# A change to a kernel

A Trainium2 kernel in Tile for eight cores. Each change is traced through the code before it is run; then its result is given, and at the end why.

## The inputs

From the reference program:

~~~python
D_MODEL = 1024
BATCH = 1
SEQ = 512
DEPTH = 1
N_ATTN_HEADS = 8
HEAD_DIM = 64
ATTN_WIDTH = N_ATTN_HEADS * HEAD_DIM
N_CONV_GROUPS = 8
CONV_GROUP_DIM = 64
CONV_WIDTH = N_CONV_GROUPS * CONV_GROUP_DIM
CONV_KSIZE = 3
D_FF = 2816
Q_BLOCK = 128
N_SUBLAYERS = 3
N_MOD = 3
EPS = 1e-6
FFN_RES_WEIGHT = 0.5
MIX_IN_WIDTH = 3 * CONV_WIDTH + 3 * ATTN_WIDTH + 2 * D_MODEL
CHUNK = 64
PLE_DIM = 256
GMLP_GROUPS = 8
GMLP_GROUP_DIM = 128
GMLP_WIDTH = GMLP_GROUPS * GMLP_GROUP_DIM
GMLP_BLOCK = 128
FOX_HEADS = 16
FOX_HEAD_DIM = 64
FOX_WIDTH = FOX_HEADS * FOX_HEAD_DIM
CONV_WIDTH_2 = 3
N_BRANCH = 2
IN_COLS = 2 * GMLP_WIDTH + 3 * FOX_WIDTH + FOX_HEADS + N_BRANCH * D_MODEL
_drawn_inputs = setup_float32
def setup_float32(seed=0):
    out = dict(first_inputs(seed))
    for name, value in second_inputs(seed + 1).items():
        if name != "x":
            out[name + "_2"] = value
    return out
def setup_float32(seed=0):
    import zlib
    import numpy as np
    out = dict(_drawn_inputs(seed))
    spreads = {}
    factors = {'norm1_g': 8.0,
     'norm2_g': 6.278,
     'b_merge': 8.0,
     'norm3_g': 45.82,
     'norm_mix_g_2': 4.313,
     'gmlp_ln_g_2': 8.0,
     'gmlp_ln_b_2': 8.0,
     'norm_ffn_g_2': 12.215,
     'conv_b_2': 12.459,
     'norm_ple_g_2': 200.0,
     'norm_final_g_2': 22.534,
     'gmlp_b_s_2': 3.014,
     'p_2': 8.0,
     'w_ple_2': 8.0,
     'w_ple_gate_2': 8.0}
    for name, (base, spread) in spreads.items():
        noise = np.random.default_rng([zlib.crc32(name.encode()), seed]).standard_normal(out[name].shape)
        drawn = base * np.exp(spread * noise) if base else spread * noise
        out[name] = __import__('jax').numpy.asarray(drawn.astype(out[name].dtype))
    for name, factor in factors.items():
        out[name] = (out[name] * factor).astype(out[name].dtype)
    return out
def setup_inputs():
    return {k: jnp.asarray(v).astype(jnp.bfloat16) for k, v in setup_float32(0).items()}
~~~

## The kernel

This version passes the check below. Parts that the changes do not touch are left out, as marked.

~~~python
import contextlib
import random
import einops
import numpy as np
from concourse import mybir
import concourse.bass as bass
from concourse.masks import make_identity
BF = mybir.dt.bfloat16
F32 = mybir.dt.float32
I32 = mybir.dt.int32
FH = mybir.dt.float16
HS = 2.0 ** -8
PS = 2.0 ** -6
GS = 2.0 ** -6
# ... lines 15 to 18 left out
D = 1024
FF = 2816
FL = 352
# ... lines 22 to 30 left out
NC = 4
CT = 128
LT = 16
GW = 736
JS = ((0, 128), (1, 128), (2, 96))
ALL = ("core_a", "core_b", "hbm")
def input_shard_spec():
    return {
# ... lines 39 to 49 left out
        "gmlp_ln_g_2": (None, ALL),
        "gmlp_ln_b_2": (None, ALL),
        "b_f_2": (None, ALL),
        "conv_w": (None, None, ALL),
        "w_ada": (None, ALL, None),
# ... lines 55 to 58 left out
def kernel(tc, ins, outs):
    nc = tc.nc
    with (
        tc.sbuf_pool(name="w", bufs=1) as wp,
        tc.sbuf_pool(name="a", bufs=2) as ap,
        tc.psum_pool(name="ps", bufs=1) as pp,
    ):
        with tc.manual_schedule():
            body(tc, nc, ins, outs[0], wp, ap, pp)
def body(tc, nc, ins, out, wp, ap, pp):
    PACE = 0.5
    TICK = 3413.0
    BIASES = (2000.0, 3000.0, 4000.0, 5000.0, 6000.0, 8000.0)
    TRIES = 36
    GROUP = 3
# ... lines 74 to 81 stand in the diff
    ops = []
    vts = []
    cur = [0]
    def real_tile(pool, shape, dt, name, tag, n):
        uid[0] += 1
        nm = f"{name}_{uid[0]}"
        if tag is None:
            return pool.tile(shape, dt, name=nm)
        return pool.tile(shape, dt, name=nm, tag=f"{tag}_{n}", bufs=1)
    class VT:
        def __init__(self, pool, shape, dt, name, tag, real=None, slot=None, ready=0.0):
# ... lines 93 to 96 left out
            self.psum = pool is pp
# ... lines 98 to 100 left out
    class View:
# ... lines 102 to 108 left out
        def rearrange(self, p, **k):
            return self._n("rearrange", (p,), k, einops.rearrange(self.sh, p, **k))
        def unsqueeze(self, d):
            return self._n("unsqueeze", (d,), {}, np.expand_dims(self.sh, d))
        def to_broadcast(self, shp):
            return self._n("to_broadcast", (shp,), {}, np.broadcast_to(self.sh, shp))
# ... lines 115 to 138 left out
    def wt(shape, dt=BF, name="w", tag=None, bufs=1):
        if tag:
            SLOTS.setdefault(tag, bufs)
        return make(wp, shape, dt, name, tag)
    def at(shape, dt=BF, tag="t", bufs=2):
        SLOTS.setdefault(tag, bufs)
        return make(ap, shape, dt, tag, tag)
    def mm_ps(shape=(128, 2, 256), dt=F32):
        return make(pp, shape, dt, "mm", "mm")
    def s_ps(shape, dt=F32):
        return make(pp, shape, dt, "sm", "mm")
# ... lines 150 to 155 left out
    def add(eng, fn, reads, writes, cost, lat, func=None):
        o = Op()
        o.eng, o.fn, o.cost, o.lat, o.func, o.i = eng, fn, cost, lat, func, len(ops)
        o.alt = None
        o.cfg = None
        o.xfer = None
        o.deps = set()
        o.chunk = cur[0]
        o.vts = []
        for v in reads + writes:
            if v.vt not in o.vts:
                o.vts.append(v.vt)
        for v in reads:
            o.deps.update(i for sh, i in v.vt.wr if overlap(v.vt, sh, v.sh))
        for v in writes:
            o.deps.update(i for sh, i in v.vt.wr if overlap(v.vt, sh, v.sh))
            o.deps.update(i for sh, i in v.vt.rd if overlap(v.vt, sh, v.sh))
        for v in writes:
            same = lambda sh: sh.shape == v.sh.shape and sh.strides == v.sh.strides and sh.__array_interface__["data"] == v.sh.__array_interface__["data"]
            v.vt.wr = [(sh, i) for sh, i in v.vt.wr if not same(sh)]
            v.vt.rd = [(sh, i) for sh, i in v.vt.rd if not same(sh)]
            v.vt.wr.append((v.sh, o.i))
        for v in reads:
            v.vt.rd.append((v.sh, o.i))
        o.deps.discard(o.i)
        for t in o.vts:
            t.users += 1
        ops.append(o)
        return o
# ... lines 185 to 213 left out
    class Eng:
        def __init__(self, key, real):
            self.key, self.real = key, real
        def __getattr__(self, name):
            def call(*args, **kw):
# ... lines 219 to 229 left out
                def fn():
# ... lines 231 to 233 left out
                    if name == "dma_start" and outs_ and last_pe[0] is not None:
                        tc.add_manual_dep(r.ins, last_pe[0].ins.name, SYNC, reason="pace")
# ... lines 236 to 256 left out
    def flex(out, in_, scale=None, bias=None):
        if not rec[0]:
            return S.activation(out, in_, ACT.Copy, scale=1.0 if scale is None else scale)
        def fa():
            if bias is not None:
                return nc.scalar.activation(res(out), res(in_), ACT.Identity, scale=res(scale), bias=res(bias))
            return nc.scalar.activation(res(out), res(in_), ACT.Copy, scale=1.0 if scale is None else res(scale))
        def fv():
            if bias is not None:
                return nc.vector.tensor_scalar(out=res(out), in0=res(in_), scalar1=res(scale), scalar2=res(bias), op0=ALU.mult, op1=ALU.add)
            if scale is None:
                return nc.vector.tensor_copy(res(out), res(in_))
            return nc.vector.tensor_scalar_mul(res(out), res(in_), res(scale))
        rd = [v for v in (in_, scale, bias) if isinstance(v, View)]
        o = add("DVE", None, rd, [out], 0.0, 0.0)
        o.alt = {"Act": (fa, 93 + 0.75 * out.n + (150 if isinstance(scale, View) else 0)),
                 "DVE": (fv, 68 + 1.04 * out.n * (1.0 if in_.vt.psum else 0.5))}
        o.cost, o.lat = o.alt["DVE"][1], 140.0
        return o
    def flexp(name, **kw):
        if not rec[0]:
            return getattr(nc.vector, name)(**kw)
        def on(e_):
            return lambda: getattr(e_, name)(**{k_: res(x) for k_, x in kw.items()})
        rd = [v for k_, v in kw.items() if isinstance(v, View) and k_ != "out"]
        n = kw["out"].n
        o = add("DVE", None, rd, [kw["out"]], 0.0, 0.0)
        one = name in ("tensor_scalar", "tensor_copy")
        o.alt = {"DVE": (on(nc.vector), 68 + (0.52 if one else 1.04) * n), "Pool": (on(nc.gpsimd), 80 + (1.1 if one else 2.35) * n)}
        o.cost, o.lat = o.alt["DVE"][1], 150.0
        return o
    V, S, P, SY, PE = Eng("DVE", nc.vector), Eng("Act", nc.scalar), Eng("Pool", nc.gpsimd), Eng("SP", nc.sync), Eng("PE", nc.tensor)
    last_pe = [None]
    def mm(*a, **k):
        return PE.matmul(*a, **k)
# ... lines 292 to 296 left out
    def finish():
# ... lines 298 to 314 left out
        def simulate(prio):
# ... lines 316 to 321 left out
            last = {}
# ... lines 323 to 449 left out
        for k in range(TRIES):
# ... lines 451 to 455 left out
            if r[0] is not None and (best is None or r[0] < best[0]):
# ... lines 457 to 459 left out
        end, order, alive, groups = best
        def realize(t):
            if t.real is None:
# ... lines 463 to 465 left out
        for i, s, e in order:
            o = ops[i]
            if o.xfer:
# ... lines 469 to 479 left out
                inc = cc.remote_dma_broadcast_einops(res(dst if out_ is None else out_), res(src), remote_sem=cc.sems[k], **kw)
                cc.wait_inc(cc.sems[k], inc, acquire=[res(dst)])
                k += 1
                left.remove(i)
                if not left:
                    blk.__exit__(None, None, None)
                continue
            for t in o.vts:
                realize(t)
            o.ins = o.alt[e][0]() if o.alt else o.fn()
    cc1 = wt([128, 1], BF, "cc1")
    S.dma_start(out=cc1[:], in_=ins["c"][0, :].unsqueeze(1))
    dum = wt([128, 1], F32, "dum")
    V.memset(dum[:], 0.0)
    S.activation(dum[:], dum[:], ACT.Silu)
# ... lines 495 to 509 stand in the diff
    ident = wt([128, 128], BF, "ident")
    make_identity(nc, ident[:])
    W = {}
    def piece(name, cost, fn, last=False, first=None):
        fn()
    def alloc(key, mk):
        if key not in W:
            W[key] = mk()
        return W[key]
    gate = {}
    def gated(q, i, key):
        if i in gate.get(key, {}):
            tc.add_manual_dep(q.ins, gate[key][i].ins.name, SYNC, reason="pace")
        return q
    def q_gu(key, name):
        src = ins[name]
        kk = 4 if key == "gu1" else 2
        def mk():
            w = wt([128, 8, GW], BF, "gu", "gu", 2)
# ... lines 529 to 535 stand in the diff
                                    in_=src[0, hk * kk * 128:(hk + 1) * kk * 128, bass.ds(pid * FL + half * FF, FL)].rearrange("(k p) c -> p k c", p=128)), i, key)
            piece(key, 272 * kk, fn, i == 16 // kk - 1)
    def q_dn(key, name):
        src = ins[name]
        for j, n in JS:
            for hf in range(2):
                def fn(j=j, n=n, hf=hf):
                    w = alloc(key, lambda: wt([128, 3, D], BF, "dn", "dn", 2))
                    return SY.dma_start(out=w[0:n, j, hf * 512:(hf + 1) * 512], in_=src[0, j * 128:j * 128 + n, hf * 512:(hf + 1) * 512])
                piece(key, 400, fn, j == 2 and hf == 1)
    def q_cols(key, mk, parts):
        for i, (lo, n, name, off) in enumerate(parts):
            hs = 4 if n > 64 else 2 if n > 2 else 1
            for hf in range(hs):
                kk = 8 // hs
                def fn(lo=lo, n=n, name=name, off=off, hf=hf, kk=kk):
                    w = alloc(key, mk)
                    return SY.dma_start(out=w[:, hf * kk:(hf + 1) * kk, lo:lo + n],
                                        in_=ins[name][0, hf * kk * 128:(hf + 1) * kk * 128, bass.ds(pid * n + off, n)].rearrange("(k p) c -> p k c", p=128))
                piece(key, 364 if n > 2 else 448, fn, i == len(parts) - 1 and hf == hs - 1)
    def q_one(key, mk, dst, src, cost, last=True):
        def fn():
            w = alloc(key, mk)
            return SY.dma_start(out=dst(w), in_=src())
        piece(key, cost, fn, last)
    identh = wt([128, 128], FH, "identh")
    onesd = wt([128, 128], BF, "onesd")
    V.memset(onesd[:], 1.0 / D)
    ones1c = wt([128, 1], F32, "ones1c")
    V.memset(ones1c[:], 1.0)
    onesf = wt([128, 128], F32, "onesf")
    V.memset(onesf[:], 1.0)
    epsf = wt([128, NC * LT], F32, "epsf")
    V.memset(epsf[:], EPS / 128.0)
# ... lines 570 to 574 left out
    def send(cc, dst, src, pat=None, out=None, **kw):
        if pat:
            kw["repeat"] = pat
        if rec[0]:
            by = dst.n * dst.sh.shape[0] * (4 if dst.vt.dt is F32 else 2)
            o = add("Pool", None, [src], [dst], by / 360.0, 0.0, "coll")
            o.xfer = (dst, src, out, kw)
            return o
        (s,) = cc.sems
        inc = cc.remote_dma_broadcast_einops(dst if out is None else out, src, remote_sem=s, **kw)
        cc.wait_inc(s, inc, acquire=[dst])
    def send2(stream, dsts, srcs):
        def fn():
            ds = [res(d_) for d_ in dsts]
            with tc.collective(replica_groups=G, shared_outs=ds, sems=2, stream=stream) as c2:
# ... lines 590 to 603 stand in the diff
    eva = [None] * NC
    evb = [None] * NC
    sgs = [None] * NC
    M = {}
    def sq_of(hh, n=LT):
        sq = at([128, 8, n], BF, "sq", 3)
        S.activation(sq[:], hh, ACT.Square)
        return sq
    def sumsq(sq, n=LT):
        ps = s_ps([128, n])
        for j in range(8):
            mm(ps[:], lhsT=onesd[:], rhs=sq[:, j, :], start=(j == 0), stop=False)
        mm(ps[:], lhsT=onesf[:], rhs=epsf[:, 0:n], start=False, stop=True)
        return ps
    def powinv(x, n=LT, np_=128, pre=None):
        y0 = at([np_, n], F32, "ry", 2)
        V.tensor_scalar(out=y0[:].bitcast(I32), in0=x.bitcast(I32), scalar1=-0.5, scalar2=RSEED, op0=ALU.mult, op1=ALU.add)
        z = at([np_, n], F32, "rz", 2)
        V.tensor_tensor(out=z[:], in0=y0[:], in1=y0[:], op=ALU.mult)
        V.scalar_tensor_tensor(out=z[:], in0=z[:], scalar=RK, in1=x, op0=ALU.mult, op1=ALU.mult)
        q = at([np_, n], F32, "rq", 2)
        V.scalar_tensor_tensor(out=q[:], in0=z[:], scalar=RB, in1=z[:], op0=ALU.add, op1=ALU.mult)
        w = at([np_, n], F32, "rw", 2)
        V.scalar_tensor_tensor(out=w[:], in0=z[:], scalar=RA, in1=y0[:], op0=ALU.add, op1=ALU.mult)
        if pre:
            pre()
        y = at([np_, n], F32, "inv", 4)
        V.scalar_tensor_tensor(out=y[:], in0=q[:], scalar=RD, in1=w[:], op0=ALU.add, op1=ALU.mult)
        return y
# ... lines 633 to 635 left out
    S.activation(cact[:], cc1[:], ACT.Silu)
    cT = wt([128, 2], BF, "cT")
    V.tensor_copy(cT[:, 0:1], cact[:])
    V.tensor_tensor(out=cT[:, 1:2], in0=cact[:], in1=cT[:, 0:1], op=ALU.subtract)
    bps = s_ps([128, 80], BF)
    tr(bps[:], stage3[:], ident[0:80, 0:80])
# ... lines 642 to 644 left out
    def ada_send(wa, t0, nt):
        g = at([128, 8, nt], F32, "f2k", 5)
        with collect(g[:], "m") as cc:
            ps = s_ps([128, nt, 2])
            for t in range(nt):
                mm(ps[:, t, :], lhsT=wa[:, (t0 + t) * 128:(t0 + t + 1) * 128], rhs=cT[:], start=True, stop=True)
            loc = wt([128, nt], F32, "modl")
            gate["gu1"] = {2: V.tensor_reduce(out=loc[:], in_=ps[:], axis=AX.X, op=ALU.add)}
            send(cc, g[:], loc[:], AGP)
        return g
    def ada_recv(g, nt, v0, mod):
        red = wt([128, nt], F32, "modr")
        V.tensor_reduce(out=red[:], in_=g[:].rearrange("p r t -> p t r"), axis=AX.X, op=ALU.add)
        return V.tensor_tensor(out=mod.rearrange("p v j -> p (v j)"), in0=red[:], in1=bada[:, v0 * 8:v0 * 8 + nt], op=ALU.add)
    def scale_vec(mod, idx, g):
# ... lines 660 to 667 stand in the diff
    xsq = at([128, 8, 64], BF, "zz", 3)
# ... lines 669 to 687 stand in the diff
            cc.wait_inc(cc.sems[c], inc, acquire=[ut[c][:]])
    for c in range(NC):
        h[c] = at([128, 8, LT], F32, "h", 8)
        S.activation(h[c][:], xps[:, :, c * LT:(c + 1) * LT], ACT.Copy)
    for i, n in enumerate(vecs):
        src = ins[n]
        src = src[:] if len(src.shape) == 1 else src[0, :]
        SY.dma_start(out=stage[i * 8 + 16:(i + 3) * 8, :], in_=src.rearrange("(j p) -> j p", p=128))
    SY.dma_start(out=stage[81:83, :], in_=ins["b_merge"][0, :, bass.ds(pid * 128, 128)])
    SY.dma_start(out=stage[83:86, 0:64], in_=ins["conv_w"][0, :, :])
    q = SY.dma_start(out=wa_a[:, 2 * D:3 * D], in_=wada[0, :, 2 * D:3 * D])
    tc.add_manual_dep(q.ins, um.ins.name, SYNC, reason="pace")
# ... lines 700 to 710 left out
    for c in range(NC):
        u[c] = wrap(ut[c], "big", c, U0[c])
        h[c] = wrap(h[c], "h", c, 0.0)
    W["gu1"] = wrap(W["gu1"], "gu", 0, 0.0)
    W["dn1"] = wrap(W["dn1"], "dn", 1, T0 + 6500.0)
    gA2 = ada_send(wrap(wa_a, "dn", 0, T0 + 6000.0), 16, 8)
    mk_wab = lambda: wt([128, 8 * D], BF, "waB", "waw", 1)
    for v in range(3):
        q_one("wab", mk_wab, lambda w, v=v: w[:, v * 2 * D:(v + 1) * 2 * D], lambda v=v: wada[0, :, (3 + 2 * v) * D:(5 + 2 * v) * D], 800, v == 2)
# ... lines 720 to 723 left out
    q_one("wca", mk_wca, lambda w: w[0:64, :, :], lambda: ins["w_conv_out"][0, :, :].rearrange("(r p) c -> p r c", p=64), 728, False)
    q_one("wca", mk_wca, lambda w: w[64:128, :, :], lambda: ins["w_attn_out"][0, :, :].rearrange("(r p) c -> p r c", p=64), 728, True)
    q_one("wo1", lambda: wt([128, D], BF, "wo1"), lambda w: w[:], lambda: ins["w_out"][0, :, :], 780)
    q_gu("gu2", "ffn2_w_gu")
    q_dn("dn2", "ffn2_w_down")
    q_cols("win", lambda: wt([128, 8, 768], BF, "win", "win", 1),
           [(i * 128, 128, "w_in_2", off) for i, off in enumerate((0, 1024, 2048, 3072))])
    q_cols("wvf", lambda: wt([128, 8, 130], BF, "wvf"), [(0, 128, "w_in_2", 4096), (128, 2, "w_in_2", 5120)])
# ... lines 732 to 739 stand in the diff
    P.memset(e0[0:1, :], 1.0)
    def mk_bs():
        w = wt([128, 128], BF, "bs")
        P.memset(w[:], 0.0)
        return w
    q_one("bs", mk_bs, lambda w: w[0:1, :], lambda: ins["gmlp_b_s_2"][0, :, :], 10)
    stage2 = wt([8, 352], BF, "stage2")
    V.memset(stage2[:], 0.0)
    for half in range(2):
        q_one("cv", lambda: stage2, lambda w, half=half: w[half * 4 + 3:half * 4 + 4, :],
              lambda half=half: ins["conv_b_2"][0:1, bass.ds(pid * FL + half * FF, FL)], 10, False)
        q_one("cv", lambda: stage2, lambda w, half=half: w[half * 4:half * 4 + 3, :],
              lambda half=half: ins["conv_w_2"][0, :, bass.ds(pid * FL + half * FF, FL)], 10, False)
    q_gu("gu3", "w_up_2")
    prt = wt([64, 256], BF, "pr")
    for c in range(NC):
        q_one("pr", lambda: prt, lambda w, c=c: w[c * LT:(c + 1) * LT, :],
              lambda c=c: ins["p_2"][0, 0, bass.ds(pid * LT + c * CT, LT), :], 30, c == NC - 1)
    mk_wl = lambda: wt([128, 5120], BF, "wlate", "wm", 1)
    for key, name, o in (("wba", "w_branch_a_2", 0), ("wbb", "w_branch_b_2", 1024)):
        for hf in range(2):
            q_one(key, lambda: alloc("wlate", mk_wl),
                  lambda w, o=o, hf=hf: w[:, o + hf * 512:o + hf * 512 + 512].rearrange("p (r c) -> p r c", c=128),
                  lambda name=name, hf=hf: ins[name][0, hf * 512:(hf + 1) * 512, :].rearrange("(r p) c -> p r c", p=128), 728, hf == 1)
    q_one("wo2", lambda: alloc("wlate", mk_wl), lambda w: w[:, 2048:3072], lambda: ins["w_out_2"][0, :, :], 780)
    q_dn("dn3", "w_down_2")
    for hf in range(2):
        q_one("wpl", lambda: alloc("wlate", mk_wl), lambda w, hf=hf: w[:, 3072 + hf * D:3072 + (hf + 1) * D],
              lambda hf=hf: ins["w_ple_2"][0, hf * 128:(hf + 1) * 128, :], 780, hf == 1)
    mk_wpg = lambda: wt([128, 8, D], BF, "wpg", "waw", 1)
    for k in range(16):
        q_one("wpg", mk_wpg, lambda w, k=k: w[:, k // 2, k % 2 * 512:k % 2 * 512 + 512],
              lambda k=k: ins["w_ple_gate_2"][0, k // 2 * 128:(k // 2 + 1) * 128, k % 2 * 512:k % 2 * 512 + 512], 400, k == 15)
    vec = wt([128, 128], F32, "vec")
    hbm = wt([128, 2], F32, "hbm")
    def gvec(i):
        return vec[:, 8 * i:8 * i + 8]
    s16f = wt([128, LT], F32, "s16f")
    V.tensor_reduce(out=s16f[:], in_=identf[:].rearrange("p (r t) -> p t r", t=LT), axis=AX.X, op=ALU.add)
# ... lines 779 to 785 left out
    def down_send(c, pieces, scale):
        got = at([128, D], FH, "big", 14)
        part = at([128, D], FH, "part", 3)
        for half in range(2):
            ps = mm_ps([128, 512])
# ... lines 791 to 795 left out
    def down_recv(c, got, gate=None, dst=None):
        red = s_ps([128, 8, LT])
        for db in range(8):
            mm(red[:, db, :], lhsT=got[:, db * 128:(db + 1) * 128], rhs=s16[:], start=True, stop=True)
        if dst is None:
            t = at([128, 8, LT], F32, "h", 8)
            dst = t[:]
            hn = dst
        else:
            hn = dst
        if gate is None:
            V.scalar_tensor_tensor(out=hn, in0=red[:], scalar=1.0 / PS, in1=h[c][:], op0=ALU.mult, op1=ALU.add)
        else:
            g = at([128, 8, LT], F32, "hg", 2)
            V.tensor_tensor(out=g[:], in0=red[:], in1=bc(gate, LT), op=ALU.mult)
            flexp("tensor_tensor", out=hn, in0=g[:], in1=h[c][:], op=ALU.add)
        if hn is not None and dst is hn and 't' in locals():
            h[c] = t
    def reduce_norm(c, got, gate, A, B):
        down_recv(c, got, gate() if gate else None)
        sq = sq_of(h[c][:])
        hA = at([128, 8, LT], F32, "hA", 4)
        flexp("tensor_tensor", out=hA[:], in0=h[c][:], in1=bc(A(), LT), op=ALU.mult)
        ps = sumsq(sq)
        inv = powinv(ps[:])
# ... lines 821 to 830 left out
    def gu_mms(c, w, half):
        ps = mm_ps([128, 3, CT])
# ... lines 833 to 836 left out
    def ffn(c, gk, dk):
        gu = W[gk]
        hid = at([128, 3, CT], FH, "hid", 4)
        ps = gu_mms(c, gu, 0)
# ... lines 841 to 847 left out
        ps = gu_mms(c, gu, 1)
        V.scalar_tensor_tensor(out=hid[:], in0=s[:], scalar=HS if native else 0.5 * HS, in1=ps[:], op0=ALU.mult, op1=ALU.mult)
        dn = W[dk]
        got = down_send(c, [(hid[:n, j, :], lambda hf, j=j, n=n: dn[:n, j, hf * 512:(hf + 1) * 512]) for j, n in JS], PS / HS)
# ... lines 852 to 874 left out
    def mixer(c):
# ... lines 876 to 885 left out
        V.tensor_tensor(out=vbuf[c][:, 2:2 + CT], in0=ccf[:], in1=ps0[0:64, 1, :], op=ALU.mult)
# ... lines 887 to 899 left out
        V.tensor_tensor_scan(out=pr_[:, 0:n][:, ::-1], data0=m[:, 1:n + 1][:, ::-1], data1=ones1c[:].to_broadcast([128, n]), initial=1.0,
                             op0=ALU.mult, op1=ALU.mult)
        a = at([128, 512], FH, "aprob", 2)
        V.scalar_tensor_tensor(out=a[:, 0:n], in0=m[:, 0:n], scalar=1.0, in1=pr_[:, 0:n], op0=ALU.subtract, op1=ALU.mult)
# ... lines 904 to 909 left out
        sg = at([128, 2, CT], F32, "sg", 4)
# ... lines 911 to 918 left out
        V.scalar_tensor_tensor(out=y[:], in0=vbuf[c][:, 1:1 + CT], scalar=wcol(1), in1=y[:], op0=ALU.mult, op1=ALU.add)
        V.scalar_tensor_tensor(out=y[:], in0=vbuf[c][:, 2:2 + CT], scalar=wcol(2), in1=y[:], op0=ALU.mult, op1=ALU.add)
        V.scalar_tensor_tensor(out=mine[0:64, :], in0=y[:], scalar=PS, in1=ps1[0:64, 2, :], op0=ALU.mult, op1=ALU.mult)
# ... lines 922 to 927 left out
        with collect(e[:], c) as cc:
            ops = s_ps([128, CT])
            for kb in range(c + 1):
                mm(ops[:], lhsT=vt[kb][:], rhs=aT[:, 0, kb * 128:(kb + 1) * 128], start=(kb == 0), stop=(kb == c))
            flex(mine[64:128, :], ops[64:128, :], -PS)
            send(cc, e[:], mine[:], AGP)
        evc[c] = e
        wca, wo1 = W["wca"], W["wo1"]
        pss = [mm_ps([128, CT]), mm_ps([128, CT])]
        for r in range(8):
            for ti, (lo, hi) in enumerate(((0, 64), (64, 128))):
                mm(pss[ti][:], lhsT=wca[lo:hi, r, :], rhs=evc[c][lo:hi, r, :], start=(r == 0), stop=(r == 7))
# ... lines 940 to 942 left out
        mg = at([128, CT], FH, "mg", 2)
        flexp("tensor_tensor", out=mg[:], in0=t1[:, 0, :], in1=t1[:, 1, :], op=ALU.add)
        got = down_send(c, [(mg[:], lambda hf: wo1[:, hf * 512:(hf + 1) * 512])], 0.5)
        return got
    wsT = wt([128, 128], BF, "wsT")
    sel = []
    kf = [wt([128, CT], FH, "kf", "kbx", 4) for _ in range(NC)]
    vt2 = [wt([128, 128], FH, "vt2", "vtx", 4) for _ in range(NC)]
    qz2 = [wt([128, 2, CT], FH, "qz2") for _ in range(2)]
# ... lines 952 to 954 left out
    lf96 = [wt([128, 128], F32, "lf96") for _ in range(NC)]
    cumx = [wt([128, CT], F32, "cumx", "vbx", 4) for _ in range(NC)]
    cumb = [wt([128, CT], BF, "cumb") for _ in range(NC)]
    for c in range(NC):
        P.memset(lf96[c][:], 0.0)
    for hh in range(2):
        s1 = wt([128, 1], F32, "s1")
        V.tensor_tensor(out=s1[:], in0=identf[:, hh:hh + 1], in1=identf[:, 32 + hh:33 + hh], op=ALU.add)
        V.tensor_tensor(out=s1[:], in0=s1[:], in1=identf[:, 64 + hh:65 + hh], op=ALU.add)
# ... lines 964 to 974 stand in the diff
        sq1 = sq_of(h[c][:])
        hf = at([128, 8, LT], F32, "hA", 4)
        flexp("tensor_tensor", out=hf[:], in0=h[c][:], in1=bc(gf, LT), op=ALU.mult)
        sq2 = sq_of(hf[:])
        ps1 = sumsq(sq1)
        ps2 = sumsq(sq2)
        x2 = at([128, LT], F32, "ms2", 2)
        V.tensor_scalar(out=x2[:], in0=ps1[:], scalar1=EPS, scalar2=-EPS, op0=ALU.mult, op1=ALU.add)
        V.tensor_tensor(out=x2[:], in0=x2[:], in1=ps2[:], op=ALU.add)
        inv2 = powinv(x2[:])
        hg = at([128, 8, LT], F32, "hB", 2)
        flexp("tensor_tensor", out=hg[:], in0=hf[:], in1=bc(gmix, LT), op=ALU.mult)
        inv1 = powinv(ps1[:])
        mine = at([128, 8, LT], FH, "mine8", 4)
        t = at([128, 8, CT], FH, "big", 14)
        with collect(t[:], c) as cc:
            V.tensor_tensor(out=mine[:], in0=hg[:], in1=bc1(inv2[:]), op=ALU.mult)
            send_u(cc, t, mine[:])
        u[c] = t
        hn = at([128, 8, LT], F32, "h", 8)
        flexp("tensor_tensor", out=hn[:], in0=hf[:], in1=bc1(inv1[:]), op=ALU.mult)
        h[c] = hn
    def gelu2(dst, xh):
        S.activation(dst, xh, ACT.Square)
        flexp("tensor_scalar", out=dst, in0=dst, scalar1=4.0 * 0.044715, scalar2=1.0, op0=ALU.mult, op1=ALU.add)
        flexp("tensor_tensor", out=dst, in0=dst, in1=xh, op=ALU.mult)
# ... lines 1001 to 1007 stand in the diff
        for k in range(8):
            mm(psz[:, 0, :], lhsT=win[:, k, 0:128], rhs=uk(c, k), start=(k == 0), stop=(k == 7))
        zz = at([128, 2, CT], F32, "zz", 3)
        zx = at([128, 2, CT], F32, "zx", 1)
        flex(zx[:], psz[:], 0.5)
        gelu2(zz[:], zx[:])
        zu, zv = zz[:, 0, :], zz[:, 1, :]
        st = at([128, 2], F32, "st", 2)
        V.tensor_reduce(out=st[:, 0:1], in_=zv, axis=AX.X, op=ALU.add)
        zsq = at([128, CT], F32, "zsq", 2)
        S.activation(zsq[:], zv, ACT.Square, accum_out=st[:, 1:2])
# ... lines 1019 to 1021 left out
        psg = mm_ps([128, 2, CT])
        for ti in range(2):
            for k in range(8):
                mm(psg[:, ti, :], lhsT=win[:, k, 512 + ti * 128:512 + (ti + 1) * 128], rhs=uk(c, k), start=(k == 0), stop=(k == 7))
        sg = at([128, 2, CT], F32, "sg", 4)
        S.activation(sg[:], psg[:], ACT.Tanh, scale=0.5)
        sgs[c] = sg
        psv = s_ps([128, 130])
        for k in range(8):
            mm(psv[:], lhsT=uk(c, k), rhs=wvf[:, k, :], start=(k == 0), stop=(k == 7))
        f = at([128, 2], F32, "f", 2)
        V.tensor_tensor(out=f[:], in0=psv[:, 128:130], in1=bft[:], op=ALU.add)
        flex(vt2[c][:], psv[:, 0:128])
        fa = at([128, 2], F32, "fa", 2)
        S.activation(fa[:], f[:], ACT.Abs)
        S.activation(fa[:], fa[:], ACT.Exp, scale=-1.0)
        y0 = at([128, 2], F32, "fy", 2)
        V.tensor_scalar(out=y0[:], in0=fa[:], scalar1=LB, scalar2=LA, op0=ALU.mult, op1=ALU.add)
        V.tensor_tensor(out=y0[:], in0=y0[:], in1=fa[:], op=ALU.mult)
        V.scalar_tensor_tensor(out=y0[:], in0=y0[:], scalar=1.0, in1=fa[:], op0=ALU.add, op1=ALU.mult)
# ... lines 1042 to 1044 left out
        V.scalar_tensor_tensor(out=fb[:], in0=fa[:], scalar=1.0, in1=fe[:], op0=ALU.add, op1=ALU.add)
        V.scalar_tensor_tensor(out=fa[:], in0=fa[:], scalar=1.0, in1=fe[:], op0=ALU.add, op1=ALU.subtract)
        V.reciprocal(fb[:], fb[:])
        V.tensor_tensor(out=fa[:], in0=fa[:], in1=fb[:], op=ALU.mult)
        V.scalar_tensor_tensor(out=fa[:], in0=fa[:], scalar=2.0, in1=y0[:], op0=ALU.mult, op1=ALU.add)
        V.tensor_scalar_min(f[:], f[:], 0.0)
        lf = at([128, 2], F32, "lf", 2)
        V.tensor_tensor(out=lf[:], in0=fa[:], in1=f[:], op=ALU.subtract)
# ... lines 1053 to 1058 left out
        for hh in range(2):
# ... lines 1060 to 1063 left out
        V.tensor_tensor_scan(out=cumx[c][:], data0=pc[:], data1=ones1c[:].to_broadcast([128, CT]),
                             initial=0.0 if c == 0 else cumx[c - 1][:, CT - 1:CT], op0=ALU.add, op1=ALU.mult)
# ... lines 1066 to 1068 left out
        V.tensor_tensor(out=r1[:], in0=cumx[c][0:96, :], in1=cumb[c][0:96, :], op=ALU.subtract)
        V.tensor_copy(midt[:], r1[:])
        V.tensor_copy(cumb[c][32:64, :], r1[32:64, :])
        V.tensor_tensor(out=cumb[c][64:96, :], in0=r1[64:96, :], in1=midt[64:96, :], op=ALU.subtract)
        pb = at([128, 2, 512], FH, "pb", 2)
        rs = at([128, 2], F32, "rs", 4)
        nm = at([128, 2], F32, "nm", 4)
        for hh in range(2):
            lo = hh * 64
            z, n = scores(c, qf[:, hh, :], [t[:] for t in kf], mcausal, (sel[hh][:], cumb))
            V.tensor_reduce(out=nm[:, hh:hh + 1], in_=z[:, 0:n], axis=AX.X, op=ALU.max, negate=True)
            S.activation(pb[:, hh, 0:n], z[:, 0:n], ACT.Exp, bias=nm[:, hh:hh + 1], accum_out=rs[:, hh:hh + 1])
        V.reciprocal(rs[:], rs[:])
        dg = at([128, 2, 128], FH, "dg", 1)
        for hh in range(2):
            V.tensor_scalar_mul(dg[:, hh, :], identh[:], rs[:, hh:hh + 1])
        tps = [a_ps([128, 512]) for _ in range(2)]
        for hh in range(2):
            for kb in range(c + 1):
                mm(tps[hh][:, kb * 128:(kb + 1) * 128], lhsT=pb[:, hh, kb * 128:(kb + 1) * 128], rhs=dg[:, hh, :], start=True, stop=True)
        aT = at([128, 2, 512], FH, "aT", 2)
        for hh in range(2):
            flex(aT[:, hh, 0:n], tps[hh][:, 0:n])
        mu = at([128, 2], F32, "mu", 2)
        V.tensor_reduce(out=mu[:], in_=stg[:].rearrange("p r f -> p f r"), axis=AX.X, op=ALU.add)
        V.tensor_scalar_mul(mu[:], mu[:], 1.0 / D)
        var = at([128, 1], F32, "var", 2)
        V.tensor_tensor(out=var[:], in0=mu[:, 0:1], in1=mu[:, 0:1], op=ALU.mult)
        V.tensor_tensor(out=var[:], in0=mu[:, 1:2], in1=var[:], op=ALU.subtract)
# ... lines 1098 to 1106 stand in the diff
            ops = s_ps([128, 2, CT])
            for hh in range(2):
                for kb in range(c + 1):
                    mm(ops[:, hh, :], lhsT=vt2[kb][:], rhs=aT[:, hh, kb * 128:(kb + 1) * 128], start=(kb == 0), stop=(kb == c))
            for hh in range(2):
                flex(mineb[hh * 64:hh * 64 + 64, :], ops[hh * 64:hh * 64 + 64, hh, :], 1.0 / 16.0)
            send(cc, e[:], mineb[:], AGP)
        evb[c] = e
# ... lines 1115 to 1124 stand in the diff
        wba = wl[:, 0:1024].rearrange("p (r c) -> p r c", c=128)
        wbb = wl[:, 1024:2048].rearrange("p (r c) -> p r c", c=128)
        wo2 = wl[:, 2048:3072]
        ps = mm_ps([128, 2, CT])
        for r in range(8):
            mm(ps[:, 1, :], lhsT=wbb[:, r, :], rhs=evb[c][:, r, :], start=(r == 0), stop=(r == 7))
        for r in range(8):
            mm(ps[:, 0, :], lhsT=wba[:, r, :], rhs=eva[c][:, r, :], start=(r == 0), stop=(r == 7))
        t1 = at([128, 2, CT], F32, "mt", 2)
        V.scalar_tensor_tensor(out=t1[:], in0=sgs[c][:], scalar=1.0, in1=ps[:], op0=ALU.add, op1=ALU.mult)
        mg = at([128, CT], FH, "mg", 2)
        flexp("tensor_tensor", out=mg[:], in0=t1[:, 0, :], in1=t1[:, 1, :], op=ALU.add)
        got = down_send(c, [(mg[:], lambda hf: wo2[:, hf * 512:(hf + 1) * 512])], 0.5 * PS * 16.0)
        return got
# ... lines 1139 to 1142 left out
    ups = [None] * (NC + 1)
    def new_up():
        return at([128, 2, 3, 2 + CT], FH, "up", 3)
    def setup_cv():
        cps = s_ps([128, 3, 8], BF)
# ... lines 1148 to 1150 left out
        for half in range(2):
            for j in range(3):
                for t_ in range(3):
                    flexp("tensor_scalar", out=dgc[:, half, j, t_, :], in0=ident[:], scalar1=cvec[:, j, half * 4 + t_:half * 4 + t_ + 1],
                          scalar2=HS if half else 1.0, op0=ALU.mult, op1=ALU.mult)
# ... lines 1156 to 1158 left out
    def ffn3(c):
        gu3 = W["gu3"]
        hid = at([128, 3, CT], FH, "hid", 4)
        up = ups[c]
        if c < NC - 1:
            ups[c + 1] = new_up()
        for half in range(2):
            ps = gu_mms(c, gu3, half)
            flex(up[:, half, :, 2:2 + CT], ps[:])
            if c < NC - 1:
                flexp("tensor_copy", out=ups[c + 1][:, half, :, 0:2], in_=up[:, half, :, CT:CT + 2])
            y = mm_ps([128, 3, CT])
            for j, n in JS:
                for t_ in range(3):
                    mm(y[:, j, :], lhsT=dgc[:, half, j, t_, :], rhs=up[:, half, j, t_:t_ + CT], start=(t_ == 0), stop=(t_ == 2))
            if half == 0:
                s = at([128, 3, CT], F32, "silu", 3)
                for j in range(3):
                    S.activation(s[:, j, :], y[:, j, :], ACT.Gelu_apprx_tanh, bias=cvec[:, j, 3:4])
        for j in range(3):
            V.scalar_tensor_tensor(out=hid[:, j, :], in0=y[:, j, :], scalar=cvb[:, j, :], in1=s[:, j, :], op0=ALU.add, op1=ALU.mult)
        dn3 = W["dn3"]
        return down_send(c, [(hid[:n, j, :], lambda hf, j=j, n=n: dn3[:n, j, hf * 512:(hf + 1) * 512]) for j, n in JS], PS / HS)
    pT = wt([128, 2, 64], BF, "pT")
    def setup_p():
        pps = s_ps([128, 2, 64], BF)
# ... lines 1185 to 1253 stand in the diff
        got = mixer(c)
        reduce_norm(c, got, lambda: M["G2"], lambda: M["A3"], lambda: M["B3"])
        got = ffn(c, "gu2", "dn2")
        fin_norm(c, got, lambda: M["G3"])
        if c == 0:
            setup_ws()
        got = win_stage(c)
        reduce_norm(c, got, None, lambda: gvec(6), None)
        if c == 0:
            setup_cv()
# ... lines 1264 to 1272 stand in the diff
        return g[:]
    def recv_A2():
        ada_recv(gA2, 8, 2, modA2[:])
        M["G1"] = gate_vec(modA2[:, 0, :], 0.5)
    def recv_B():
        ada_recv(M["gB"], 48, 3, modB[:])
        M["A2"] = scale_vec(modB, 1, gvec(2))[:]
        M["B2"] = modB[:, 0, :]
        M["G2"] = gate_vec(modB[:, 2, :], 1.0)
        M["A3"] = scale_vec(modB, 4, gvec(3))[:]
# ... lines 1283 to 1285 left out
    M["gB"] = ada_send(W["wab"], 0, 48)
    recv_A2()
    recv_B()
    for c in range(NC):
# ... lines 1290 to 1292 left out
~~~

## The check

Each version is built for the chip and then run in the instruction-level simulator with its race detector on. The run must end, and the outputs must be finite and agree with the reference within bounds. A version can fail by a data race, a semaphore race, a deadlock, NaN or inf, wrong values, a read of memory that it has not written, or a refusal by the build. The simulator fills memory that was never written with NaN and refuses most reads of bytes that still belong to an earlier tile. Tile gives a tile its slot at its first write; tiles of one tag take their slots in the order in which the code first writes them, while other ready work may be reordered; a deadlock over slots is found when the kernel is built. The race detector takes semaphore waits and drains, with what follows from them, as order. Queue order serves between TensorE's matmuls and transposes, except in the row-tile case below; on another engine it does not order a compute instruction's write after an earlier compute instruction's read, whatever the distance. It also counts as data races, when nothing orders them, two engines on one PSUM bank and 32-partition quadrant, reads included; two matmuls from different row tiles of one tiling mode into one bank and quadrant; and two Pool instructions in which different Q7 cores both read or both write the same 16 partitions, the cores being counted from each operand's start partition. A wait on an engine's compute instruction covers its earlier compute instructions. Most reads of SBUF or PSUM bytes last written under another tensor's name are refused, padding included.

## Change 1, to the kernel above

~~~diff
--- before.py
+++ after.py
@@ -74,8 +74,8 @@
     DBGP = True
     CFGW = 2000.0
     SLOTS = {"f2k": 4, "big": 13, "h": 8, "gu": 2, "dn": 2, "wm": 1, "win": 1, "waw": 1, "mm": 8}
-    U0 = (13600.0, 14400.0, 15200.0, 16000.0)
-    T0 = 13200.0
+    U0 = (10400.0, 11200.0, 12000.0, 12800.0)
+    T0 = 10000.0
     uid = [0]
     rec = [False]
     used = {}
@@ -495,15 +495,15 @@
     stage3 = wt([80, 128], BF, "stage3")
     S.dma_start(out=stage3[0:72, :], in_=ins["b_ada"][0, :].rearrange("(t p) -> t p", p=128))
     S.dma_start(out=stage3[72:80, :], in_=ins["norm1_g"][0, :].rearrange("(j p) -> j p", p=128))
+    pid = nc.sync.partition_id()
+    x = ins["x"]
+    xr = at([64, D], BF, "f2k", 5)
+    SY.dma_start(out=xr[:].rearrange("(c p) d -> c p d", p=LT),
+                 in_=x[0, :, :].rearrange("(c q) d -> c q d", q=CT)[:, bass.ds(pid * LT, LT), :])
     wada = ins["w_ada"]
     wa_a = wt([128, 3 * D], BF, "waA", "dn", 2)
     for v in (1, 0):
         SY.dma_start(out=wa_a[:, v * D:(v + 1) * D], in_=wada[0, :, v * D:(v + 1) * D])
-    pid = nc.sync.partition_id()
-    x = ins["x"]
-    xr = at([64, D], BF, "f2k", 5)
-    for c in range(NC):
-        SY.dma_start(out=xr[c * LT:(c + 1) * LT, :], in_=x[0, bass.ds(pid * LT + c * CT, LT), :])
     stage = wt([128, 128], BF, "stage")
     V.memset(stage[:], 0.0)
     vecs = ["norm2_g", "norm3_g", "final_g", "norm_mix_g_2", "norm_ffn_g_2", "norm_ple_g_2", "norm_final_g_2"]
@@ -529,7 +529,7 @@
             V.memset(w[:, :, 704:GW], 0.0)
             return w
         for i in range(16 // kk):
-            hk, half = i // 2, i % 2
+            half, hk = i // (8 // kk), i % (8 // kk)
             def fn(hk=hk, half=half):
                 w = alloc(key, mk)
                 return gated(SY.dma_start(out=w[:, hk * kk:(hk + 1) * kk, half * FL:(half + 1) * FL],
@@ -590,14 +590,14 @@
                 for k, (d_, s_) in enumerate(zip(ds, srcs)):
                     inc = c2.remote_dma_broadcast_einops(d_, res(s_), remote_sem=c2.sems[k], repeat="R p f -> S p R f")
                     c2.wait_inc(c2.sems[k], inc, acquire=[d_])
-        return add("Pool", fn, srcs, dsts, 1456.0, 0.0, "coll")
+        return add("Pool", fn, srcs, dsts, 728.0, 0.0, "coll")
     AGP = "R p f -> S p R f"
     def send_u(cc, t, src):
         send(cc, t[:], src, "R p j t -> S p j R t", out=t[:].rearrange("p j (r t) -> p j r t", t=LT))
     def bc(v, n):
         return v.unsqueeze(2).to_broadcast([128, 8, n])
-    def bc1(v):
-        return v.unsqueeze(1).to_broadcast([128, 8, LT])
+    def bc1(v, n=LT):
+        return v.unsqueeze(1).to_broadcast([128, 8, n])
     h = [None] * NC
     u = [None] * NC
     evc = [None] * NC
@@ -660,8 +660,6 @@
         a = wt([128, 8], F32, "A")
         V.scalar_tensor_tensor(out=a[:], in0=mod[:, idx, :], scalar=1.0, in1=g, op0=ALU.add, op1=ALU.mult)
         return a
-    gA = ada_send(wa_a, 0, 16)
-    q_gu("gu1", "ffn1_w_gu")
     xps = s_ps([128, 8, 64], BF)
     for j in range(8):
         tr(xps[:, j, :], xr[:, j * 128:(j + 1) * 128], ident[0:64, 0:64])
@@ -669,19 +667,22 @@
     S.activation(xsq[:], xps[:], ACT.Square)
     hx = at([128, 8, 64], F32, "f2k", 5)
     V.tensor_copy(hx[:], xps[:])
+    gA = ada_send(wa_a, 0, 16)
+    q_gu("gu1", "ffn1_w_gu")
     ps_ = sumsq(xsq, 64)
+    xinv = powinv(ps_[:], 64)
+    V.tensor_tensor(out=hx[:], in0=hx[:], in1=bc1(xinv[:], 64), op=ALU.mult)
     ar_ = ada_recv(gA, 16, 0, modA[:, 0:2, :])
     A1 = scale_vec(modA, 1, bada[:, 72:80])
-    xinv = powinv(ps_[:], 64, pre=lambda: V.tensor_tensor(out=hx[:], in0=hx[:], in1=bc(A1[:], 64), op=ALU.mult))
     wps_ = mm_ps()
-    for i in range(20):
+    for i in range(10):
         mm(wps_[:, i % 2, :], lhsT=ident[:], rhs=wa_a[:, 0:256], start=True, stop=True)
     ut = [at([128, 8, CT], FH, "big", 14) for _ in range(NC)]
     with tc.collective(replica_groups=G, shared_outs=[t[:] for t in ut], sems=NC, stream="u") as cc:
         for c in range(NC):
             mine = at([128, 8, LT], FH, "mine8", 4)
             hc = hx[:, :, c * LT:(c + 1) * LT]
-            V.tensor_tensor(out=hc, in0=hc, in1=bc1(xinv[:, c * LT:(c + 1) * LT]), op=ALU.mult)
+            V.tensor_tensor(out=hc, in0=hc, in1=bc(A1[:], LT), op=ALU.mult)
             um = V.tensor_tensor(out=mine[:], in0=hc, in1=bc(modA[:, 0, :], LT), op=ALU.add)
             inc = cc.remote_dma_broadcast_einops(ut[c][:].rearrange("p j (r t) -> p j r t", t=LT), mine[:],
                                                  remote_sem=cc.sems[c], repeat="R p j t -> S p j R t")
@@ -732,8 +733,9 @@
     q_cols("win2", lambda: W["win"], [(512, 128, "w_in_2", 5136), (640, 128, "w_in_2", 6160)])
     ws = wt([128, 128], BF, "ws")
     q_one("ws", lambda: ws, lambda w: w[:], lambda: ins["gmlp_w_s_2"][0, 0, :, :], 180)
-    q_one("lng", lambda: wt([128, 128], BF, "lng"), lambda w: w[:], lambda: ins["gmlp_ln_g_2"][0, :].partition_broadcast(128), 180)
-    q_one("lnb", lambda: wt([128, 128], BF, "lnb"), lambda w: w[:], lambda: ins["gmlp_ln_b_2"][0, :].partition_broadcast(128), 180)
+    lngb = wt([128, 2], BF, "lngb")
+    q_one("lng", lambda: lngb, lambda w: w[:, 0:1], lambda: ins["gmlp_ln_g_2"][0, :].unsqueeze(1), 60)
+    q_one("lnb", lambda: lngb, lambda w: w[:, 1:2], lambda: ins["gmlp_ln_b_2"][0, :].unsqueeze(1), 60)
     q_one("bft", lambda: wt([128, 2], BF, "bft"), lambda w: w[:], lambda: ins["b_f_2"][0, :].partition_broadcast(128), 60)
     e0 = wt([128, 128], BF, "e0")
     P.memset(e0[:], 0.0)
@@ -964,11 +966,20 @@
         s2 = wt([128, 128], BF, "sel")
         V.tensor_copy(s2[:], s1[:].to_broadcast([128, 128]))
         sel.append(s2)
+    lnc = wt([128, 2], F32, "lnc")
+    pm1 = wt([128, 128], F32, "pm1")
     def setup_ws():
         V.memset(ws[0:64, 64:128], 0.0)
         wps = s_ps([128, 128], BF)
         tr(wps[:], ws[:], ident[:])
         V.tensor_copy(wsT[:], wps[:])
+        V.tensor_scalar_mul(lnc[:, 0:1], lngb[:, 0:1], 1.0 / 16.0)
+        V.tensor_scalar_mul(lnc[:, 1:2], lngb[:, 1:2], float(D) / 16.0)
+        pw = s_ps([128, 2, 128])
+        mm(pw[:, 0, :], lhsT=onesd[:], rhs=wsT[:], start=True, stop=True)
+        mm(pw[:, 1, :], lhsT=e0[:], rhs=W["bs"][:], start=True, stop=True)
+        V.tensor_scalar_mul(pm1[:], pw[:, 1, :], 1.0 / 16.0)
+        V.scalar_tensor_tensor(out=pm1[:], in0=pw[:, 0, :], scalar=lnc[:, 1:2], in1=pm1[:], op0=ALU.mult, op1=ALU.add)
     def fin_norm(c, got, gate):
         down_recv(c, got, gate())
         gf, gmix = gvec(4), gvec(5)
@@ -1001,7 +1012,7 @@
         S.activation(dst, dst, ACT.Tanh, scale=2.0 * 0.7978845608028654)
         V.scalar_tensor_tensor(out=dst, in0=dst, scalar=1.0, in1=xh, op0=ALU.add, op1=ALU.mult)
     def win_stage(c):
-        win, wvf, lng, lnb, bft, bs = (W[n] for n in ("win", "wvf", "lng", "lnb", "bft", "bs"))
+        win, wvf, bft = (W[n] for n in ("win", "wvf", "bft"))
         psz = mm_ps([128, 2, CT])
         for k in range(8):
             mm(psz[:, 1, :], lhsT=uk(c, k), rhs=win[:, k, 128:256], start=(k == 0), stop=(k == 7))
@@ -1098,9 +1109,7 @@
         V.tensor_scalar(out=var[:], in0=var[:], scalar1=0.0, scalar2=EPS, op0=ALU.max, op1=ALU.add)
         iv = powinv(var[:], 1)
         vn = at([128, CT], FH, "vn", 2)
-        V.tensor_scalar(out=zv, in0=zv, scalar1=mu[:, 0:1], scalar2=iv[:, 0:1], op0=ALU.subtract, op1=ALU.mult)
-        flexp("tensor_tensor", out=zv, in0=zv, in1=lng[:], op=ALU.mult)
-        flexp("tensor_tensor", out=vn[:], in0=zv, in1=lnb[:], op=ALU.add)
+        V.tensor_scalar(out=vn[:], in0=zv, scalar1=mu[:, 0:1], scalar2=iv[:, 0:1], op0=ALU.subtract, op1=ALU.mult)
         e = at([128, 8, CT], FH, "big", 14)
         with collect(e[:], c) as cc:
             mineb = at([128, CT], FH, "mineb", 2)
@@ -1115,10 +1124,11 @@
         e = at([128, 8, CT], FH, "big", 14)
         with collect(e[:], c) as cc:
             pm = s_ps([128, CT])
-            mm(pm[:], lhsT=vn[:], rhs=wsT[:], start=True, stop=False)
-            mm(pm[:], lhsT=e0[:], rhs=bs[:], start=False, stop=True)
+            mm(pm[:], lhsT=vn[:], rhs=wsT[:], start=True, stop=True)
             minea = at([128, CT], FH, "minea", 2)
-            V.scalar_tensor_tensor(out=minea[:], in0=zu, scalar=1.0 / 16.0, in1=pm[:], op0=ALU.mult, op1=ALU.mult)
+            mx = at([128, CT], F32, "zsq", 2)
+            V.scalar_tensor_tensor(out=mx[:], in0=pm[:], scalar=lnc[:, 0:1], in1=pm1[:], op0=ALU.mult, op1=ALU.add)
+            V.tensor_tensor(out=minea[:], in0=mx[:], in1=zu, op=ALU.mult)
             send(cc, e[:], minea[:], AGP)
         eva[c] = e
         wl = W["wlate"]
@@ -1185,69 +1195,62 @@
         for j in range(2):
             tr(pps[:, j, :], prt[:, j * 128:(j + 1) * 128], ident[0:64, 0:64])
         V.tensor_copy(pT[:], pps[:])
-    hp = [None] * (NC // 2)
-    hpn = [0] * (NC // 2)
-    TP = 2 * LT
-    def tail_recv(c, got):
-        i = c // 2
-        if hp[i] is None:
-            hp[i] = at([128, 8, TP], F32, "hp", 2)
-        down_recv(c, got, None, hp[i][:, :, c % 2 * LT:(c % 2 + 1) * LT])
-        hpn[i] += 1
-    def tail(i):
-        gple, gfin = gvec(7), gvec(8)
-        hh = hp[i]
-        bcp = lambda v: v.unsqueeze(2).to_broadcast([128, 8, TP])
-        sq = sq_of(hh[:], TP)
-        h3 = at([128, 8, TP], FH, "h3", 2)
-        V.scalar_tensor_tensor(out=h3[:], in0=hh[:], scalar=GS, in1=bcp(gple), op0=ALU.mult, op1=ALU.mult)
+    TP = LT
+    ple = wt([128, 8, NC * LT], F32, "ple")
+    def setup_ple():
         wpl = W["wlate"][:, 3072:5120].rearrange("p (k c) -> p k c", c=D)
-        wpg = W["wpg"]
-        pl = mm_ps([128, 8, TP])
+        pl = mm_ps([128, 8, NC * LT])
         for db in range(8):
             for k in range(2):
-                mm(pl[:, db, :], lhsT=wpl[:, k, db * 128:(db + 1) * 128], rhs=pT[:, k, i * TP:(i + 1) * TP],
-                   start=(k == 0), stop=(k == 1))
-        ps = sumsq(sq, TP)
-        inv = powinv(ps[:], TP)
-        gp = mm_ps([128, 8, TP])
+                mm(pl[:, db, :], lhsT=wpl[:, k, db * 128:(db + 1) * 128], rhs=pT[:, k, :], start=(k == 0), stop=(k == 1))
+        flex(ple[:], pl[:], 0.5)
+    def tail(c, got):
+        gple, gfin = gvec(7), gvec(8)
+        hh = at([128, 8, LT], F32, "hp", 2)
+        down_recv(c, got, None, hh[:])
+        sq = sq_of(hh[:])
+        h3 = at([128, 8, LT], FH, "h3", 2)
+        V.scalar_tensor_tensor(out=h3[:], in0=hh[:], scalar=GS, in1=bc(gple, LT), op0=ALU.mult, op1=ALU.mult)
+        wpg = W["wpg"]
+        ps = sumsq(sq)
+        inv = powinv(ps[:])
+        gp = mm_ps([128, 8, LT])
         for db in range(8):
             for k in range(8):
                 mm(gp[:, db, :], lhsT=wpg[:, k, db * 128:(db + 1) * 128], rhs=h3[:, k, :], start=(k == 0), stop=(k == 7))
-        sg = at([128, 8, TP], F32, "hq", 2)
-        V.tensor_tensor(out=sg[:], in0=gp[:], in1=inv[:].unsqueeze(1).to_broadcast([128, 8, TP]), op=ALU.mult)
+        sg = at([128, 8, LT], F32, "hq", 2)
+        V.tensor_tensor(out=sg[:], in0=gp[:], in1=bc1(inv[:]), op=ALU.mult)
         S.activation(sg[:], sg[:], ACT.Tanh, scale=0.5 / GS)
-        t = at([128, 8, TP], F32, "hq2", 2)
-        V.scalar_tensor_tensor(out=t[:], in0=sg[:], scalar=1.0, in1=pl[:], op0=ALU.add, op1=ALU.mult)
-        hn = at([128, 8, TP], F32, "hq2", 2)
-        V.scalar_tensor_tensor(out=hn[:], in0=t[:], scalar=0.5, in1=hh[:], op0=ALU.mult, op1=ALU.add)
-        sq = sq_of(hn[:], TP)
-        hA = at([128, 8, TP], F32, "hq", 2)
-        flexp("tensor_tensor", out=hA[:], in0=hn[:], in1=bcp(gfin), op=ALU.mult)
-        ps = s_ps([TP, 1])
+        t = at([128, 8, LT], F32, "hq2", 2)
+        V.scalar_tensor_tensor(out=t[:], in0=sg[:], scalar=1.0, in1=ple[:, :, c * LT:(c + 1) * LT], op0=ALU.add, op1=ALU.mult)
+        hn = at([128, 8, LT], F32, "hq2", 2)
+        V.tensor_tensor(out=hn[:], in0=t[:], in1=hh[:], op=ALU.add)
+        sq = sq_of(hn[:])
+        hA = at([128, 8, LT], F32, "hq", 2)
+        flexp("tensor_tensor", out=hA[:], in0=hn[:], in1=bc(gfin, LT), op=ALU.mult)
+        ps = s_ps([LT, 1])
         for j in range(8):
             mm(ps[:], lhsT=sq[:, j, :], rhs=onesd[:, 0:1], start=(j == 0), stop=False)
-        mm(ps[:], lhsT=epsf[:, 0:TP], rhs=onesf[:, 0:1], start=False, stop=True)
-        inv = powinv(ps[:], 1, TP)
-        rps = [mm_ps([TP, 4, 128]) for _ in range(2)]
+        mm(ps[:], lhsT=epsf[:, 0:LT], rhs=onesf[:, 0:1], start=False, stop=True)
+        inv = powinv(ps[:], 1, LT)
+        rps = [mm_ps([LT, 4, 128]) for _ in range(2)]
         for j in range(8):
             tr(rps[j // 4][:, j % 4, :], hA[:, j, :], identf[:])
-        xos, evs = [], []
-        if i:
-            ev = wt([TP, 8, 2, 512], BF, "ev", "waw")
+        last = c == NC - 1
+        if last:
+            ev = wt([LT, 8, 2, 512], BF, "ev", "waw")
             evs = [ev[:, :, hf, :] for hf in range(2)]
         else:
-            evs = [wt([TP, 8, 512], BF, "ev", t_)[:] for t_ in ("win", "gu")]
+            evs = [wt([LT, 8, 512], BF, "ev", t_)[:] for t_ in ("win", "gu")]
+        xos = []
         for hf in range(2):
-            xo = at([TP, 512], BF, "xo", 2)
+            xo = at([LT, 512], BF, "xo", 2)
             flex(xo[:], rps[hf][:].rearrange("p j d -> p (j d)"), inv[:, 0:1])
             xos.append(xo)
-        send2(i, evs, [x_[:] for x_ in xos])
+        send2(c, evs, [x_[:] for x_ in xos])
         for hf in range(2):
-            for cc_ in range(2):
-                c = 2 * i + cc_
-                (SY, S)[cc_ if i else 0].dma_start(out=out[0, c * CT:(c + 1) * CT, hf * 512:(hf + 1) * 512].rearrange("(r p) d -> p r d", p=LT),
-                                                   in_=evs[hf][cc_ * LT:(cc_ + 1) * LT, :, :])
+            (SY, S)[hf if last else 0].dma_start(out=out[0, c * CT:(c + 1) * CT, hf * 512:(hf + 1) * 512].rearrange("(r p) d -> p r d", p=LT),
+                                                 in_=evs[hf])
     def chunk(c):
         got = ffn(c, "gu1", "dn1")
         reduce_norm(c, got, lambda: M["G1"], lambda: M["A2"], lambda: M["B2"])
@@ -1264,9 +1267,8 @@
         got = ffn3(c)
         if c == 0:
             setup_p()
-        tail_recv(c, got)
-        if hpn[c // 2] == 2:
-            tail(c // 2)
+            setup_ple()
+        tail(c, got)
     def gate_vec(src, k):
         g = wt([128, 8], F32, "G")
         V.tensor_scalar_mul(g[:], src, k / PS)
~~~

### Trace

1. The diff in order.
 - `U0`, `T0`: planner start estimates.
 - `xr`: four loads become one with split views, moved before the `wa_a` loads.
 - `q_gu`: order of `half` and `hk`.
 - `send2` cost; `bc1` gains `n`.
 - Opening: `ada_send(wa_a, 0, 16)` and `q_gu("gu1")` move after the transposes. `xinv` is applied to all of `hx`, `A1` per chunk. Warm-up goes from 20 to 10 matmuls.
 - `lng`, `lnb` [128,128] become `lngb` [128,2].
 - `setup_ws` also makes `lnc` and `pm1`; a PSUM tile `pw` is new.
 - `win_stage`: `vn` loses gain and bias; `pm` is a single matmul; `mx` uses tag "zsq".
 - Tail: per chunk (16 rows), `ple` made once, `ev` through "win", "gu", "waw"; `send2(c, …)` runs four times.

2. Planner numbers. `U0` and `T0` reach `wrap` as ready times. Data dependences come from `o.deps`, not from these, so the values move only the planner's choices. `728.0` is likewise an estimate.

3. The `xr` load. Destination: `xr[:].rearrange("(c p) d -> c p d", p=LT)`, shape [4,16,1024]. Source: `x` viewed [4,128,1024], cut to rows `pid*16 .. +16`, shape [4,16,1024]. Element (c,p,d) comes from row c*128 + pid*16 + p and belongs in partition c*16 + p, as the four old loads had it. For c=3, p=15 that is partition 63, the last of `xr`.
 The Trainium skill's DMA page warns that an SBUF-side pattern whose non-leading dim steps whole partitions mis-addresses. Is this one? Written out, the dims are 16 rows x 4, 1 row x 16, 1 x 1024. Taken literally, dim 1 steps a partition, and rows 1..15 would land past the row in partition 0. However, 16 x 1 row equals the outer step, so the first two dims are exactly one dim of 64 partitions with step 1, unlike the page's example `(k p) f -> p k f`, whose order cannot be joined. If the pair is joined when lowered, the destination is [64,1024] and legal; if not, 60 partitions of `xr` stay unwritten and the transposes read them. The printed lines do not show the lowering. This stays the open risk.

4. `pid` is on `nc.sync` and now precedes its first use in the `x` slice; the `wa_a` loads do not need it. `xr` takes its "f2k" slot at this write, still before any other printed "f2k" tile.

5. `q_gu`. kk=4: i=0..3 gives (half,hk) = (0,0),(0,1),(1,0),(1,1). kk=2: i=0..7 gives half=i//4, hk=i%4, so i=3 is (0,3) and i=7 is (1,3). Every block is loaded once and the padding memset stays. The gate at i=2 uses `gate["gu1"]`, set by the `ada_send` that now stands directly before `q_gu("gu1")`. Its `tensor_reduce` waits on the `wa_a` loads, issued earlier on SP than the gated load, so there is no cycle.

6. Opening arithmetic. `xps` is written by eight transposes, then read by `xsq`, `hx` and later `h[c]`. `sumsq(xsq, 64)` gives [128,64]; `bc1(xinv[:], 64)` is [128,8,64], matching `hx`. Then per chunk `hc *= A1`, then `+ modA[:,0,:]`. Before, `A1` came first and `xinv` second; the product is the same. `A1` comes from `scale_vec` after `ada_recv`, before the chunk loop. In-place writes use the same view on one engine, under Tile's dependences.
 Warm-up at i=9 writes `wps_[:,1,:]`; nothing printed reads `wps_`. `xps` holds 1 KiB and the `ada_send` tile 16*2*4 = 128 bytes; tiles of tag "mm" are one bank each.

7. `lngb`. Sources are `ins[...][0,:]` with shard spec `(None, ALL)`: 1024/8 = 128 values, `unsqueeze(1)` gives [128,1], as `cc1` is loaded. Both columns are written by DMA before `setup_ws` reads them; `overlap` on the views gives the dependence. `W["lng"]` is no longer unpacked, and `bs` is reached as `W["bs"]`, created when `q_one("bs", …)` calls `fn()`.

8. GMLP algebra. `zv` has tokens on partitions (`lhsT=uk`), so `pm[f,t]` = sum over s of vn[s,f]*wsT[s,t], with features on partitions. Gain is therefore a per-partition scalar. Bias contributes b[f] times the column sum of `wsT`: `pw[:,0]` is that sum / D, and `lnc[:,1]` is b*D/16, giving b*sum/16. `pw[:,1]` from `e0` (row 0 ones) is bs[t], scaled 1/16. `mx = pm*g/16 + pm1`, then `* zu`: the old value with its 1/16.
 The second `start=True` in `pw` clears bits of the bank, not data (the Trainium skill's PSUM page), and the first group is complete. DVE reads wait on the matmuls.

9. Operands there. `scalar_tensor_tensor` takes `pw` or `pm` from PSUM and `pm1` from SBUF: one PSUM input. Scalars are fp32 [128,1]. `mx` shares "zsq" shape [128,CT] F32. `setup_ws()` runs at c=0 before `win_stage(0)`, so `pm1` and `lnc` are written before any read. Is `pm1` read half made? The last write precedes `win_stage(0)` and is in `v.vt.wr`; closed.

10. `setup_ple`. `pl` [128,8,64] F32 is 2048 bytes, one bank. Each db has a group k=0,1, closed before the next opens. `pT` covers all 64 columns after `setup_p()`, called first. `flex(ple, pl, 0.5)` carries the factor that `hn` had before. Chunk 3 reads `ple[:,:,48:64]`, inside 64.

11. Tail shapes. `hh` [128,8,16] is filled by `down_recv(..., None, hh[:])` without touching `h[c]`. `bc` gives [128,8,16]; `gp` is 512 bytes. The final `ps` is [16,1] from `sq[:,j,:]` and `epsf[:,0:16]`; `powinv(ps, 1, LT)` fits. `rps` are [16,4,128] F32, one bank each; `xo` [16,512] BF; `inv[:,0:1]` has 16 partitions. All start at partition 0.

12. `ev` slots. [16,8,512] BF is 8192 bytes, inside "gu" 11776 and "win" 12288; the last, 16384, equals `wpg`. Chunks 0..2 each need "win", free only after `win_stage(3)`. Can that block chunk 3? Tails 0..2 may then hold `xo`, `rps` and `inv` while waiting: tail 0 has its two `xo`; tails 1 and 2 can keep four banks of eight and two of four `inv`. Chunk 3 still has banks and `inv` to pass `win_stage(3)`. `gu2` frees its slot after ffn2 of chunk 3, `gu3` already holding the other. For c=3, "waw" frees after the `gp` matmuls, which precede its `ev`. No cycle in the printed lines; the planner body is left out.

13. Reuse of `ev` by ev1: the out DMA of ev0 is a user of its tile, and `shared_outs` brings remote arrival under the collective as with "big". Output: each c writes rows c*128..+127, both halves, once; r*16+p matches the sender order. The waits of `send2` are unchanged per call.

14. Space: `ple` 2048, `pm1` 512 and small columns are added. `hp`, `hq`, `hq2` lose 1024 each and `h3` 512, with `lng`/`lnb` 512. The sum falls.

15. Weighing. Everything but the `xr` view closes. The riskiest access is that view; its outer step of 16 rows times 4 and inner step of 1 row times 16 make one run over partitions 0..63, so the destination names exactly the bytes the four loads named. Forecast: passes, with the remaining chance on unwritten `xr` partitions if the dims are kept apart.

Verdict before the run: it passes the check (chance of passing: 66 in 100).

### Result

The version read memory that it had not written, or went out of bounds.

~~~text
concourse.bass_interp.WorkerFailure: Worker process crashed during simulation: 1 (exit code 1), 2 (exit code 1), 3 (exit code 1), 4 (exit code 1), 5 (exit code 1), 6 (exit code 1), 7 (exit code 1), 8 (exit code 1)
Worker 1 raised ValueError: f2k_4_115: access pattern [[16384, 4], [1, 16384]] at element offset 0, with 2-byte elements, spans bytes [0, 32768) of each partition, counted from the tensor's first byte there, but the tensor's bytes there are [0, 2048). On trn2 a run past the end does not wrap into the next partition: it lands on whatever is allocated after the tensor in the same one. Keep the access inside the tensor, or allocate one tensor that covers the whole range
(The other workers' errors are in this exception's `raised`, and on stderr.)
~~~

## Trying a fix

Step 3 left this open, and the run decides against it. In `[[16384, 4], [1, 16384]]` for `f2k_4_115`, 16384 is 16 rows of 1024 elements: `p` was joined with `d`, not `c` with `p`, so partition 0 starts a 32768-byte run in a 2048-byte row. Four slices of `xr` cure it.

~~~diff
--- before.py
+++ after.py
@@ -499,6 +499,6 @@
     x = ins["x"]
     xr = at([64, D], BF, "f2k", 5)
-    SY.dma_start(out=xr[:].rearrange("(c p) d -> c p d", p=LT),
-                 in_=x[0, :, :].rearrange("(c q) d -> c q d", q=CT)[:, bass.ds(pid * LT, LT), :])
+    for c in range(NC):
+        SY.dma_start(out=xr[c * LT:(c + 1) * LT, :], in_=x[0, bass.ds(pid * LT + c * CT, LT), :])
     wada = ins["w_ada"]
     wa_a = wt([128, 3 * D], BF, "waA", "dn", 2)
~~~

Each load now starts at partition c*16 and steps one row over 16 partitions, so 0..63 are written with the same source rows and nothing runs past 2048 bytes. The loads stay ahead of `wa_a`, so the early start survives. No space is added. The first run stopped at the opening, so the execution of the three tails that need the single "win" slot remains untested in the simulator; that is the main risk. Chance of passing: 76 in 100.

The patched version passed the check.

The patched version passed the check; it was not run on a chip. The run confirms that four slices of `xr` cure the fault, with the loads still ahead of the `wa_a` loads. It also settles the forecast's worry about the "win" slot. The patch gives up the single merged DMA, a small part of the change. The rest of change 1 passed as a whole, so no hunk is proven alone.

## Why change 1 failed

The deciding rule is in the Trainium skill's DMA page: on the SBUF side the partition comes from dim 0 alone. A later dim that steps whole rows, or that runs longer than the row as the joined `p` and `d` do here, goes on inside the same partition, into whatever is allocated there.

Before the change, each load named one slice of `xr` whose dim 0 walked 16 partitions row by row, so no later dim left its partition.

On trn2 the load would go wrong too: the same page gives such accesses as measured there, with data landing in unrelated SBUF bytes. This kernel was not run on a chip.

The trace in hindsight. Step 3 reached the right line, quoted the rule and left it as the open risk; step 15 then forecast a pass on it. The forecast rests on c and p being joined, but being contiguous in the flat numbering does not favour that pair: p and d are equally contiguous. The rule does not exempt a split whose dims could be rejoined. So step 15's claim that the destination names exactly the bytes of the four loads is false for the pattern that was built. Step 3 is right that the view's dim order differs from the page's example, but that difference does not lift the rule. Steps 3 and 15 also expected a failure to show as a read of unwritten `xr` partitions; the run stopped at the load's own access pattern. Step 3's literal reading, rows 1..15 running on past the row, was what the message reports.

Step 14's "The sum falls" holds for the tiles that the diff changes: 2560 bytes and small columns per partition are added, and the items that it lists as dropped come to 4096. Step 12's answer that no deadlock arises holds: the patched version keeps the tail code, and it passed.

To carry over. When several DMAs into SBUF are merged through a `rearrange` that splits the partition axis, check that dim 0 alone walks the partitions; a later dim stepping whole rows runs along one partition, even where the flat addresses look contiguous.
